# A change to a kernel

A Trainium2 kernel in raw Bass. Each change is traced through the code before it is run; then its result is given, and at the end why.

## The inputs

From the reference program:

~~~python
D_MODEL = 1024
BATCH = 1
SEQ = 256
DEPTH = 1
CHUNK = 64
Q_BLOCK = 128
SB_HEADS = 8
SB_HEAD_DIM = 64
SB_WIDTH = SB_HEADS * SB_HEAD_DIM
RW_HEADS = 8
RW_HEAD_DIM = 64
RW_WIDTH = RW_HEADS * RW_HEAD_DIM
W_LORA = 64
A_LORA = 64
G_LORA = 128
GN_EPS = RW_HEAD_DIM * 1e-5
N_BRANCH = 2
SB_COLS = 3 * SB_WIDTH
RW_COLS = 3 * RW_WIDTH + W_LORA + A_LORA + G_LORA
GATE_COLS = N_BRANCH * D_MODEL
IN_COLS = SB_COLS + RW_COLS + GATE_COLS
D_FF = ((8 * D_MODEL + 3 * 256 - 1) // (3 * 256)) * 256
RMS_EPS = 1e-6
D_MIX = D_MODEL
POOL_WIDTH = D_MIX // 4
POOL_WINDOWS = (2, 4, 8, 16)
N_POOL_GROUPS = len(POOL_WINDOWS)
POOL_GROUP_DIM = POOL_WIDTH // N_POOL_GROUPS
SSD_WIDTH = D_MIX - POOL_WIDTH
SSD_HEAD_DIM = 64
SSD_HEADS = SSD_WIDTH // SSD_HEAD_DIM
SSD_GROUPS = 4
SSD_HEADS_PER_GROUP = SSD_HEADS // SSD_GROUPS
SSD_STATE = 128
SSD_CONV = 4
SSD_CHUNK = 128
SSD_CONV_DIM = SSD_WIDTH + 2 * SSD_GROUPS * SSD_STATE
N_EXPERT_GROUPS = 4
EXPERTS_PER_GROUP = 8
TOP_K = 2
def setup_inputs(seed=0):
    out = dict(first_inputs(seed))
    for name, value in second_inputs(seed + 1).items():
        if name != "x":
            out[name + "_2"] = value
    return out
def setup_inputs(seed=0):
    import zlib
    import numpy as np
    out = dict(_drawn_inputs(seed))
    spreads = {}
    factors = {'lnx_b': 3.911, 'conv_b_2': 3.17, 'b_group_2': 8.0, 'b_router_2': 4.998, 'd_skip_2': 3.068}
    for name, (base, spread) in spreads.items():
        noise = np.random.default_rng([zlib.crc32(name.encode()), seed]).standard_normal(out[name].shape)
        drawn = base * np.exp(spread * noise) if base else spread * noise
        out[name] = __import__('jax').numpy.asarray(drawn.astype(out[name].dtype))
    for name, factor in factors.items():
        out[name] = (out[name] * factor).astype(out[name].dtype)
    return out
~~~

## The kernel

This version passes the check below. Parts that the changes do not touch are left out, as marked.

~~~python
import numpy as np
import concourse.bass as bass
from concourse import mybir
from contextlib import ExitStack
F32 = mybir.dt.float32
F32R = mybir.dt.float32r
U8 = mybir.dt.uint8
I32 = mybir.dt.int32
ALU = mybir.AluOpType
ACT = mybir.ActivationFunctionType
AX = mybir.AxisListType
P = 128
SEQ = 256
NT = SEQ // P
D = 1024
KD = D // P
HEADS = 8
DH = 64
WID = HEADS * DH
PAIRS = HEADS // 2
CH = 64
# ... lines 22 to 24 left out
KF = FF // P
# ... lines 26 to 36 left out
EXPERTS = 32
EG = 4
# ... lines 39 to 43 left out
CAP = 64
RING = 3
# ... lines 46 to 55 stand in the diff
        at += w
    return out, at
CONST, NCONST = const_layout()
def host_constants():
    c = np.zeros((P, NCONST), np.float32)
    i, j = np.arange(P)[:, None], np.arange(P)[None, :]
    same = (i // CH) == (j // CH)
    def put(name, v):
        a, b = CONST[name]
        c[:, a:b] = v
    put("ident", i == j)
    put("ones", 1.0)
# ... lines 68 to 74 stand in the diff
    a, b = CONST["head_sum"]
    s = np.zeros((P, PAIRS, HEADS), np.float32)
    t = np.zeros((P, PAIRS, P), np.float32)
# ... lines 78 to 86 left out
    put("thirty_second", 1.0 / 32)
    put("rev_group", np.tile(EG - np.arange(EG), NT)[None, :])
    put("rev_expert", np.tile(EXPERTS - np.arange(EXPERTS), NT)[None, :])
# ... lines 90 to 102 stand in the diff
    out = np.zeros((P, GRP, SEQ + P), np.float32)
    for g, w in enumerate(WINDOWS):
        band = ((s <= t) & (s > t - w)) / np.minimum(t + 1, w) - (s == t)
# ... lines 106 to 114 left out
def par_columns():
    out, block, at = {}, [], 0
# ... lines 117 to 123 left out
def ada_banks(turn):
    return ([("as", ADA_EARLY[turn - 1])] if turn else []) + ([("ad", ADA_EARLY[turn])] if turn < len(ADA_EARLY) else [])
def plan_banks():
    o = [("par", 0)] + [("hT", 0, kk) for kk in range(4)]
    for mm in RW_ORDER:
# ... lines 129 to 133 left out
    o += [("z", h) for h in range(HEADS)] + [("v", i) for i in range(NT)]
    o += [("tok", 0, a) for a in range(4)]
    for mm in range(2):
# ... lines 137 to 161 stand in the diff
    o += [("mg", dm) for dm in range(KD)]
    o += [("mo", i, n) for n in range(2) for i in range(NT)]
# ... lines 164 to 184 left out
ADA_EARLY = (0, 1, 2, 3, 4, 5, 10, 11)
# ... lines 186 to 188 left out
QTOK = 4 * SEQ
NORM1, RW, PROJ, PREP, TOKENS, WKV, GATES, MERGE, POST1, FFN, DOWN, PROJ2, CONV, SCAN, MIXED, MOE = range(16)
# ... lines 191 to 197 stand in the diff
    ("kT", QTOK, RW, TOKENS), ("vT", QTOK, RW, TOKENS), ("b", QTOK, PROJ, TOKENS),
# ... lines 199 to 209 stand in the diff
    ("fT", KF * SEQ, FFN, DOWN), ("fh", KF * SEQ, FFN, DOWN), *[(f"hrw{n}", SLOT, RW, (PROJ, PROJ, RW)[n]) for n in range(3)],
    ("hh0", KD * SEQ, RW, PROJ), ("hl0", KD * SEQ, RW, PROJ),
    *[(f"hi{n}", SLOT, GATES, PROJ2) for n in range(3)],
# ... lines 213 to 231 left out
PLACED = {
# ... lines 233 to 240 left out
    "oneT": 17472, "gate": 17728, "lg": 17792, "dif": 17920, "xn3": 17920, "gup": 18432, "kh": 18432,
    "gates3": 18432, "acs": 18432, "ea": 18480, "da": 18512, "dtmp": 18544, "dt": 18576, "parrow": 18944, "u": 18944,
    "vp": 19456, "hh0": 19456, "hi2": 19456, "ew2_5": 19968, "a": 21504, "btok": 21504, "ew2_0": 22016, "bh": 22528,
# ... lines 244 to 250 stand in the diff
    at = {name: (PLACED[name], PLACED[name] + w) for name, w, _, _ in BUFFERS}
    for a, _, first, last in BUFFERS:
# ... lines 253 to 258 left out
def build(nc, A, out):
    BANK = plan_banks()
    ctx = ExitStack()
    with ctx:
        sems = {}
        def S(name):
            if name not in sems:
                sems[name] = ctx.enter_context(nc.semaphore(name))
            return sems[name]
        start = {}
        def sb(name, shape, dt=F32):
            start[name] = -(-nc.sbuf_base // 32) * 32
            return ctx.enter_context(nc.sbuf_tensor(name, shape, dt))
# ... lines 272 to 278 stand in the diff
        small = sb("small", [P, 616])
        crowded = sb("crowded", [P, 1], I32)
# ... lines 281 to 284 left out
        bank = [ctx.enter_context(nc.psum_tensor(f"bank{b}", [P, 512], F32)) for b in range(8)]
        bank_full = [S(f"bank_full{b}") for b in range(8)]
        bank_free = [S(f"bank_free{b}") for b in range(8)]
        def K(name):
            a, b = CONST[name]
            return con[:, a:b]
# ... lines 291 to 298 stand in the diff
            assert at[0] <= 616
            return small[:, at[0] - w:at[0]]
        ss, ms, sd, rstd = ([tiny(4) for _ in range(7)] for _ in range(4))
        omu, total, pc, modc = tiny(14), tiny(16), tiny(16), tiny(48)
# ... lines 303 to 305 left out
        def B(name, *dims):
            a, b = where[name]
            ap = arena[:, a:b]
            if len(dims) == 1:
                return ap.rearrange("p (a b) -> p a b", a=dims[0])
            if len(dims) == 2:
                return ap.rearrange("p (a b c) -> p a b c", a=dims[0], b=dims[1])
            if len(dims) == 3:
                return ap.rearrange("p (a b c d) -> p a b c d", a=dims[0], b=dims[1], c=dims[2])
            return ap
        junk, first_junk, parrow, cb = B("junk"), B("first_junk"), B("parrow", NPAR), B("cb", KD)
        g1, g2, wua, gup, npost, fpost, fin = (B(n) for n in ("g1", "g2", "wua", "gup", "npost", "fpost", "fin"))
        xn = [B(f"xn{n}", NT) for n in range(4)]
        osb, gT, bon, tmp, bh, kh, kT, vT, bT = (B(n, 4) for n in ("osb", "gT", "bon", "tmp", "bh", "kh", "kT", "vT", "b"))
# ... lines 320 to 322 left out
        kr = B("kr", PAIRS, NT, 2)
        az, rz = B("az", HEADS), B("rz", HEADS)
        vp, zb = B("vp", NT, HEADS), B("zb", NT, HEADS)
# ... lines 326 to 332 stand in the diff
        mo, dno, fT, sil = B("mo", NT), B("dno", NT), B("fT", KF), B("sil", 2)
        hi, hi_rw = ([rounded(f"{b}_high{n}", [SLOT], "arena", where[f"{b}{n}"][0]) for n in range(3)] for b in ("hi", "hrw"))
# ... lines 335 to 354 left out
        one, oneT = rounded("one_r", [NT, 2 * P], "arena", where["one"][0]), rounded("one_turned", [SEQ], "arena", where["oneT"][0])
# ... lines 356 to 361 left out
        def write(pe, key):
            b, turn = BANK[key]
            if turn:
                pe.wait_ge(bank_free[b], turn)
            return bank[b]
        def full(key):
            return bank_full[BANK[key][0]], 1
        def filled(eng, key):
            b, turn = BANK[key]
            eng.wait_ge(bank_full[b], turn + 1)
            return bank[b]
        def free(key):
            return bank_free[BANK[key][0]], 1
        def drained(eng, key):
            b, turn = BANK[key]
            eng.wait_ge(bank_free[b], turn + 1)
# ... lines 378 to 386 left out
        for c, last in enumerate((("qk", 1), ("qk", 3), ("v", 1))):
# ... lines 388 to 420 left out
        for n, (key, parts, last) in enumerate(W):
# ... lines 422 to 567 left out
        def _(pe):
# ... lines 569 to 723 left out
            def ada_sum(c):
                drained(pe, ("ad", c))
                ps = write(pe, ("as", c))
                if c in SPREAD_CHUNKS:
                    o = 64 * (c % 2)
                    for k in range(KD):
                        last = mm(ps[o:o + 64, k:k + 1], modp[c][:, 64 * k:64 * k + 64], K("thirty_second")[:, 0:1],
                                  start=True, stop=True)
                elif c in COLUMN_CHUNKS:
                    for j in range(4):
                        last = mm(ps[:, j:j + 1], modp[c][:, j * P:(j + 1) * P], K("thirty_second")[:, 0:1],
                                  start=True, stop=True)
                else:
                    last = mm(ps[:, 0:512], K("thirty_second"), modp[c], start=True, stop=True)
                last.then_inc(*full(("as", c)))
            def ada(turn):
                if turn:
                    ada_sum(ADA_EARLY[turn - 1])
                if turn < len(ADA_EARLY):
                    ada_chunk(ADA_EARLY[turn])
# ... lines 744 to 767 left out
            for j in range(2):
                gate_ps = write(pe, ("ga", j))
                for h in range(4 * j, 4 * j + 4):
# ... lines 771 to 782 left out
                    mm(ps[:, SEQ:SEQ + P], K("neg_suffix"), rz[:, h, SEQ:SEQ + P], start=False, stop=True,
                       skip_group_check=True).then_inc(*full(("l", h)))
# ... lines 785 to 787 left out
            for p in range(PAIRS):
# ... lines 789 to 792 left out
                for h in range(2):
                    d = DH * h
                    n = 2 * p + h
                    mm(ps[d:d + DH, 0:SEQ], vtok[:, 0, n * DH:(n + 1) * DH], az[:, n, 0:SEQ], start=True, stop=False,
                       skip_group_check=True)
                    last = mm(ps[d:d + DH, P:SEQ], vtok[:, 1, n * DH:(n + 1) * DH], az[:, n, SEQ:SEQ + P],
                              start=False, stop=True, skip_group_check=True)
# ... lines 800 to 912 stand in the diff
                    last = mm(ps[:, h * SEQ:(h + 1) * SEQ], K("head_mean"), yT[:, 2 * j + h, :], start=True, stop=True)
# ... lines 914 to 926 left out
            def branch_out(dm, half):
                ps = write(pe, ("mg", dm)) if half == 0 else bank[BANK["mg", dm][0]]
                wkey, src = (("sb_out", (osb_hi, osb_lo)), ("rw_out", (orw_hi, orw_lo)))[half]
# ... lines 930 to 1310 left out
        def _(act):
# ... lines 1312 to 1436 left out
            def to_tokens(i):
                ps = filled(act, ("tok", i, 0))
                A_(zb[:, i, :, DH:P], ps[:, :].rearrange("p (h d) -> p h d", h=HEADS), ACT.Copy).then_inc(*free(("tok", i, 0)))
                ps = filled(act, ("tok", i, 1))
                A_(btok[:, i, :], ps[:, :], ACT.Copy).then_inc(*free(("tok", i, 1)))
# ... lines 1442 to 1451 left out
            def ada_rows(c):
                ps = filled(act, ("ad", c))
                dst, src = modp[c], ps[:, :]
                if c in SPREAD_CHUNKS:
                    dst, src = dst.rearrange("p (k q) -> p q k", k=KD), src.rearrange("p (q k) -> p q k", k=KD)
                A_(dst, src, ACT.Copy).then_inc(*free(("ad", c)))
            for p in range(PAIRS):
                if p == 2:
# ... lines 1460 to 1490 stand in the diff
            A_(hT_hi[3][:, :, :], hT[:, :, :], ACT.Copy).then_inc(S("h3_high"), 1)
# ... lines 1492 to 1495 left out
            A_(osb_hi[:, :, :], osb, ACT.Copy).then_inc(S("osb_high"), 1)
# ... lines 1497 to 1499 left out
            A_(nmr[0:HEADS, :], nmr[0:HEADS, :], ACT.Sqrt).then_inc(S("y_sd"), 1)
# ... lines 1501 to 1505 left out
            act.wait_ge(S("orw"), 1)
            A_(orw_hi[:, :, :], orw, ACT.Copy).then_inc(S("orw_high"), 1)
# ... lines 1508 to 1510 left out
            for dm in range(KD):
                act.wait_ge(S("merged"), dm + 1)
                A_(merged_hi[:, dm, :], gates[dm], ACT.Copy).then_inc(S("merged_high"), 1)
# ... lines 1514 to 1707 left out
            with act.Else():
                with act.Fori(0, EP) as it:
                    for x in range(2):
                        for i in range(NT):
                            act.wait_ge(S("hidden"), it * 8 + (4 * x + 2 * i + 2))
                            A_(sa[:, i, :], bank[4 + 2 * i][:, :], ACT.Silu).then_inc(S("sa"), 1)
                        for i in range(NT):
                            act.wait_ge(S("turns"), it * 4 + (2 * x + i + 1))
                            A_(acT[:, i, :, :], bank[4 + 2 * i][:, :].rearrange("p (f t) -> p f t", f=KE), ACT.Copy
                               ).then_inc(S("turned"), 1)
# ... lines 1718 to 1727 left out
            act.dma_start(out_tok[:, 1, 512:D], xres[:, 1, 512:D]).then_inc(S("stored"), 16)
        @block.gpsimd
        def _(pool):
            pool.wait_ge(S("csil"), 1)
            nc.gpsimd.tensor_copy(cb, csil.unsqueeze(2).to_broadcast([P, KD, 32])).then_inc(S("cb"), 1)
            strict = K("strict").unsqueeze(1).unsqueeze(1).to_broadcast([P, 4, 2, P])
# ... lines 1734 to 1736 left out
            for half in range(2):
                pool.wait_ge(S("att_ln"), half + 1)
                hs = slice(4 * half, 4 * half + 4)
                nc.gpsimd.tensor_tensor(rz[:, hs, :], rz[:, hs, :], az[:, hs, :], ALU.add).then_inc(S("att_sum"), 1)
                pool.wait_ge(S("att_sum"), half + 1)
                nc.gpsimd.tensor_tensor(diagonal(rz, half), diagonal(rz, half), strict, ALU.mult).then_inc(S("att_sp"), 1)
# ... lines 1743 to 1754 stand in the diff
            for c in range(KF // 2):
# ... lines 1756 to 1759 left out
        def _(dve):
# ... lines 1761 to 1766 left out
            def cast(ap, *shape):
                return ap.to_broadcast(list(shape))
            sq_seen = [0]
            def inverse_root(n, halves):
                sq_seen[0] += NT * halves
                dve.wait_ge(S("sq"), sq_seen[0])
                src = ss[n][:, 0:NT]
                if halves == 2:
                    v = ss[n].rearrange("p (i h) -> p i h", h=2)
                    link(V.tensor_tensor(ms[n][:, 0:NT], v[:, :, 0], v[:, :, 1], ALU.add))
                    src = ms[n][:, 0:NT]
                V.tensor_scalar(ms[n][:, 0:NT], src, 1.0 / D, EPS, ALU.mult, ALU.add).then_inc(S("ms"), 1)
                dve.wait_ge(S("sd"), WHOLE_NORM[n])
                link(V.reciprocal(rstd[n][:, 0:NT], sd[n][:, 0:NT]))
            def pre_norm(n, s, spread=False):
                inverse_root(n, 1)
                for i in range(NT):
                    dst, src = xn[s][:, i, :], xres[:, i, :]
                    if spread:
                        dst, src = dst.rearrange("t (k p) -> t k p", k=KD), src.rearrange("t (p k) -> t k p", k=KD)
# ... lines 1787 to 1872 left out
                    link(V.tensor_copy(lvl[:, :], B("lvlf")))
# ... lines 1874 to 1913 left out
            V.tensor_tensor(kr[:, :, :, 1, :], by_tile(rT), by_tile(aT), ALU.mult).then_inc(S("kr_r"), 1)
            dve.wait_ge(S("e_exc"), 1)
            V.scalar_tensor_tensor(kr[:, :, :, 0, :], by_tile(kkT), -1.0, by_tile(lw), ALU.mult, ALU.mult).then_inc(S("kr_k"), 1)
            dve.wait_ge(S("e_inv"), 1)
            V.tensor_tensor(bh, bT, tmp, ALU.mult)
            V.tensor_tensor(kh, kT, tmp, ALU.mult).then_inc(S("bk_hat"), 1)
            V.tensor_tensor(ch, cast(tot.unsqueeze(3), P, 4, 4, CH), ch, ALU.subtract).then_inc(S("to_end"), 1)
            dve.wait_ge(S("e_suf"), 1)
            V.tensor_tensor(bT, bT, cum, ALU.mult)
            V.tensor_tensor(kT, kT, cum, ALU.mult).then_inc(S("bk_bar"), 1)
# ... lines 1924 to 1937 left out
            def to_tokens(i):
# ... lines 1939 to 1946 stand in the diff
                V.tensor_scalar(az[:, h, :], ps[:, 0:384], 0.0, None, ALU.min).then_inc(*free(("l", h)))
# ... lines 1948 to 1954 stand in the diff
                    o, k0 = 64 * (c % 2), 8 * (c // 2)
                    V.tensor_tensor(modc[o:o + 64, k0:k0 + KD], ps[o:o + 64, 0:KD], b_perm[o:o + 64, k0 - 24:k0 - 24 + KD],
                                    ALU.add).then_inc(*free(("as", c)))
                elif c in COLUMN_CHUNKS:
                    V.tensor_tensor(modc[:, 4 * c:4 * c + 4], ps[:, 0:4], par("b_ada_2", 4 * c, 4), ALU.add).then_inc(*free(("as", c)))
                else:
                    g = (g1 if c < 6 else g2)[:, 512 * (c % 2):512 * (c % 2) + 512]
# ... lines 1962 to 2015 stand in the diff
                                ps[:, :].rearrange("p (a b) -> p a b", a=2), ALU.subtract).then_inc(*free(("m", j)))
# ... lines 2017 to 2023 left out
            V.tensor_scalar(nmr[0:HEADS, :], ps[0:HEADS, 0:SEQ], 1.0 / DH, GN_EPS, ALU.mult, ALU.add).then_inc(*free(("vn",)))
            dve.wait_ge(S("y_sd"), 1)
            V.reciprocal(nmr[0:HEADS, :], nmr[0:HEADS, :]).then_inc(S("y_inv"), 1)
# ... lines 2027 to 2040 left out
            V.tensor_tensor(orw, yT, gT, ALU.mult).then_inc(S("orw"), 1)
            dve.wait_ge(S("orw_high"), 1)
            V.tensor_tensor(orw_lo[:, :, :], orw, orw_hi[:, :, :].bitcast(F32), ALU.subtract).then_inc(S("orw_low"), 1)
# ... lines 2044 to 2324 left out
            V.tensor_tensor(one_flat, slot, of_quad(posq, 0), ALU.is_equal).then_inc(S("one"), 1)
# ... lines 2326 to 2348 left out
                    V.tensor_tensor(one_flat, slot, of_quad(posq, t), ALU.is_equal).then_inc(S("one"), 1)
# ... lines 2350 to 2458 left out
~~~

## The check

Each version is built for the chip and then run in the instruction-level simulator with its race detector on. The run must end, and the outputs must be finite and agree with the reference within bounds. A version can fail by a data race, a semaphore race, a deadlock, NaN or inf, wrong values, a read of memory that it has not written, or a refusal by the build. The simulator fills memory that was never written with NaN and refuses most reads of bytes that still belong to an earlier tile.

## Change 1, to the kernel above

~~~diff
--- before.py
+++ after.py
@@ -46,10 +46,10 @@
 LEVELS = 6
 NPAR = 3
 def const_layout():
-    names = [("ident", P), ("ones", P), ("neg_suffix", P), ("neg_ones", P), ("strict", P), ("gram_mask", 4 * P),
+    names = [("ident", P), ("ones", P), ("neg_suffix", P), ("neg_ones", P), ("strict", P), ("gram_mask", 4 * CH),
              ("head_block", P), ("head_mean", P), ("scan_reset", SEQ), ("head_sum", PAIRS * HEADS),
              ("head_spread", PAIRS * P), ("causal", P), ("after", P), ("thirty_second", P),
-             ("rev_group", NT * EG), ("rev_expert", NT * EXPERTS), ("slot", CAP)]
+             ("rev_group", NT * EG), ("rev_expert", NT * EXPERTS), ("slot", CAP), ("eye", CH)]
     at, out = 0, {}
     for n, w in names:
         out[n] = (at, at + w)
@@ -68,7 +68,9 @@
     put("neg_suffix", -1.0 * (i >= j))
     put("neg_ones", -1.0)
     put("strict", i < j)
-    put("gram_mask", np.concatenate([same & (i < j), same & (i <= j)] * 2, axis=1))
+    r, t = i % CH, np.arange(CH)[None, :]
+    put("gram_mask", np.concatenate([r < t, r <= t] * 2, axis=1))
+    put("eye", r == t)
     put("head_block", same)
     put("head_mean", same / DH)
     put("scan_reset", (np.arange(SEQ) % CH != 0)[None, :])
@@ -90,13 +92,13 @@
     put("slot", 1.0 + np.arange(CAP)[None, :])
     return c
 def host_level_masks():
-    i, j = np.arange(P)[:, None], np.arange(P)[None, :]
-    m = np.zeros((P, 2, LEVELS, P), np.float32)
+    i, j = np.arange(CH)[:, None], np.arange(CH)[None, :]
+    m = np.zeros((P // CH, CH, 2, LEVELS, CH), np.float32)
     for n in range(LEVELS):
         s = 1 << n
         low = (i // (2 * s) == j // (2 * s)) & ((i // s) % 2 == 1) & ((j // s) % 2 == 0)
-        m[:, 0, n] = low
-        m[:, 1, n] = low.T
+        m[:, :, 0, n] = low
+        m[:, :, 1, n] = low.T
     return m.reshape(P, -1)
 def host_bands():
     t, s = np.arange(SEQ)[None, :], np.arange(SEQ)[:, None]
@@ -137,25 +139,18 @@
         o += [("ga", mm)] + [("l", h) for h in range(4 * mm, 4 * mm + 4)]
     o += [("tok", 1, a) for a in range(4)]
     o += [("o", 0), ("o", 1)] + ada_banks(0) + [("o", 2), ("o", 3)]
-    ada = 1
-    for i in range(NT):
-        o += [("g", i, h) for h in range(HEADS)]
-        o += [("n", i, q) for q in range(2)]
-        for lv in range(1, LEVELS):
-            o += [("x", i, lv, q) for q in range(2)]
-            if lv % 2:
-                o += ada_banks(ada)
-                ada += 1
-            for q in range(2):
-                o += ([("d", i, lv, q)] if lv < LEVELS - 1 else []) + [("dt", i, lv, q)]
-        o += [("w1", i, q) for q in range(2)]
-        o += ada_banks(ada)
-        ada += 1
-        o += [("u", i, q) for q in range(2)]
-        if i == 0:
-            o += [("ry", 0), ("psi", 0), ("psi", 1), ("phi", 1), ("y", 0), ("s", 1)]
-        else:
-            o += [("ry", 1), ("psi", 2), ("phi", 2), ("s", 2), ("y", 1)]
+    both = [(i, q) for i in range(NT) for q in range(2)]
+    o += [("g", i, q, e) for i, q in both for e in range(2)] + ada_banks(1)
+    o += [("n", i, q) for i, q in both]
+    for lv in range(1, LEVELS):
+        o += [("x", i, lv, q) for i, q in both] + ada_banks(lv + 1)
+        for i, q in both:
+            o += ([("d", i, lv, q)] if lv < LEVELS - 1 else []) + [("dt", i, lv, q)]
+    o += [("w1", i, q) for i, q in both] + ada_banks(LEVELS + 1)
+    o += [("u", i, q) for i, q in both] + ada_banks(LEVELS + 2)
+    o += [("ry", 0, c) for c in range(2)] + [("psi", 0), ("psi", 1), ("phi", 1)]
+    o += [("ry", 1, c) for c in range(2)] + [("psi", 2), ("phi", 2)]
+    o += [("s", 1), ("y", 0, 0), ("y", 0, 1), ("s", 2), ("y", 1, 0), ("y", 1, 1)]
     o += [("m", mm) for mm in range(2)]
     o += [("ga", mm) for mm in range(2, 5)] + [("vn",)]
     o += [("ga", mm) for mm in range(5, 7)] + [("vb", mm) for mm in range(2)] + [("ga", 7)]
@@ -191,7 +186,7 @@
 BUFFERS = [
     ("junk", D, MERGE, MIXED), ("first_junk", D, NORM1, NORM1), ("parrow", NPAR * P, NORM1, RW), ("g1", D, PREP, MIXED), ("g2", D, PREP, MOE),
     ("wua", WID, NORM1, RW), ("gup", WID, NORM1, RW), ("cb", KD * 32, NORM1, MIXED), ("npost", D, MERGE, POST1),
-    ("xn0", NT * D, NORM1, NORM1), ("lvlf", 2 * LEVELS * P, NORM1, RW),
+    ("xn0", NT * D, NORM1, NORM1), ("lvlf", 2 * LEVELS * CH, NORM1, RW),
     ("osb", QTOK, TOKENS, MERGE), ("gT", QTOK, RW, GATES), ("bon", QTOK, PROJ, GATES),
     ("tmp", QTOK, RW, GATES), ("nmr", SEQ, RW, GATES),
     ("kr", 2 * QTOK, PROJ, WKV), ("bh", QTOK, PROJ, WKV), ("kh", QTOK, PROJ, WKV),
@@ -199,11 +194,11 @@
     ("rT", QTOK, RW, PROJ), ("lora", 2 * SEQ, RW, RW), ("a", QTOK, RW, PROJ), ("lw", QTOK, RW, PROJ),
     ("kk", QTOK, RW, PROJ), ("cum", QTOK, RW, PROJ), ("qk", 2 * QTOK, PROJ, TOKENS), ("v", NT * WID, PREP, TOKENS),
     ("az", HEADS * 384, PREP, TOKENS), ("rz", HEADS * 384, PREP, TOKENS),
-    ("vp", NT * HEADS * P, TOKENS, WKV), ("btok", NT * WID, TOKENS, WKV), ("ktok", NT * WID, TOKENS, WKV),
+    ("vp", NT * HEADS * DH, TOKENS, WKV), ("btok", NT * WID, TOKENS, WKV), ("ktok", NT * WID, TOKENS, WKV),
     ("zb", NT * HEADS * P, TOKENS, WKV),
-    ("modp", 2 * 512, TOKENS, GATES), ("gm", HEADS * 4 * P, WKV, WKV), ("dd", HEADS * P, WKV, WKV),
-    ("ddT", HEADS * P, WKV, WKV), ("xx", HEADS * P, WKV, WKV), ("up", HEADS * DH, WKV, WKV),
-    ("tk", HEADS * DH, WKV, WKV), ("phi", 2 * PAIRS * P, WKV, WKV), ("psi", 3 * PAIRS * P, WKV, WKV),
+    ("modp", 2 * 512, TOKENS, GATES), ("gm", NT * HEADS * 4 * CH, WKV, WKV), ("dd", NT * HEADS * CH, WKV, WKV),
+    ("ddT", NT * HEADS * CH, WKV, WKV), ("xx", NT * HEADS * CH, WKV, WKV), ("up", NT * HEADS * DH, WKV, WKV),
+    ("tk", NT * HEADS * DH, WKV, WKV), ("phi", 2 * PAIRS * DH, WKV, WKV), ("psi", 3 * PAIRS * DH, WKV, WKV),
     ("ry", QTOK, WKV, WKV), ("y", QTOK, WKV, GATES),
     ("orw", QTOK, GATES, MERGE), ("gates0", 4 * SEQ, TOKENS, POST1), *[(f"gates{n}", 4 * SEQ, GATES, POST1) for n in range(1, 4)],
     ("mo", NT * D, POST1, POST1), ("xn1", NT * D, POST1, FFN), ("fpost", D, FFN, DOWN),
@@ -244,7 +239,7 @@
     "cum": 23552, "gates0": 23552, "hh1": 23552, "dno": 23552, "wp": 23552, "sz": 24064, "xh": 24064, "tmp": 24576,
     "g1": 25600, "lw": 25600, "gtmp": 26112, "g2": 26624, "lvlf": 26624, "junk": 27648, "bon": 27648, "fin": 27648,
     "osb": 28672, "kk": 28672, "fpost": 28672, "ysq": 28672, "one": 28672, "acT": 29184, "modp": 29696, "xn1": 29696,
-    "xn2": 29696, "ew2_4": 30208, "kT": 30720, "tk": 30720, "orw": 30720, "ry": 31232, "sil": 31744, "cb": 32256,
+    "xn2": 29696, "ew2_4": 30208, "kT": 30720, "tk": 20480, "orw": 30720, "ry": 31232, "sil": 31744, "cb": 32256,
     "gateq": 32256, "rs": 32320, "nmr": 32512,
 }
 def place(limit):
@@ -272,7 +267,7 @@
         def rounded(name, shape, buffer, words=0):
             return nc.alloc_sbuf_tensor_at(name, [P] + shape, F32R, offset=start[buffer] + 4 * words)
         con = sb("con", [P, NCONST])
-        lvl = sb("lvl", [P, 2 * LEVELS * P], U8)
+        lvl = sb("lvl", [P, 2 * LEVELS * CH], U8)
         parcol = sb("parcol", [P, PARBLOCK[-1]])
         xres = sb("xres", [P, NT, D])
         hT = sb("hT", [P, KD, SEQ])
@@ -291,8 +286,8 @@
         def par(name, n=0, w=1):
             return parcol[:, PARCOL[name] + n:PARCOL[name] + n + w]
         def lmask(lv, turned):
-            m = lvl[:, (turned * LEVELS + lv) * P:(turned * LEVELS + lv + 1) * P]
-            return m.unsqueeze(1).to_broadcast([P, 4, P])
+            m = lvl[:, (turned * LEVELS + lv) * CH:(turned * LEVELS + lv + 1) * CH]
+            return m.unsqueeze(1).to_broadcast([P, 4, CH])
         at = [0]
         def tiny(w):
             at[0] += w
@@ -326,7 +321,7 @@
         btok, ktok = B("btok", NT), B("ktok", NT)
         modp = {c: (junk[:, 512 * (c % 2):512 * (c % 2) + 512] if c in ADA_LATE else B("modp", 2)[:, c % 2])
                 for c in ADA_EARLY + ADA_LATE}
-        gm, dd, ddT, xx, up, tk = (B(n, HEADS) for n in ("gm", "dd", "ddT", "xx", "up", "tk"))
+        gm, dd, ddT, xx, up, tk = (B(n, NT, HEADS) for n in ("gm", "dd", "ddT", "xx", "up", "tk"))
         phi, psi = B("phi", 2, PAIRS), B("psi", 3, PAIRS)
         ryT, yT, orw = B("ry", PAIRS), B("y", PAIRS), B("orw", PAIRS)
         gates = [B(f"gates{j // 4}", 4)[:, j % 4] for j in range(16)]
@@ -800,113 +795,137 @@
                 last.then_inc(*full(("o", p)))
             pe.wait_ge(S("bk_hat"), 1)
             pe.wait_ge(S("kr_r"), 1)
-            chunk = 1
-            for i in range(NT):
-                for h in range(HEADS):
-                    o, p = DH * (h % 2), h // 2
-                    ps = write(pe, ("g", i, h))
-                    right = kr[o:o + DH, p, i, :, :].rearrange("p s t -> p (s t)")
-                    mm(ps[:, 0:2 * P], bh[o:o + DH, p, i * P:(i + 1) * P], right, start=True, stop=True)
-                    mm(ps[:, 2 * P:4 * P], kh[o:o + DH, p, i * P:(i + 1) * P], right, start=True,
-                       stop=True).then_inc(*full(("g", i, h)))
-                def group(key, q, left, right):
-                    ps = write(pe, key)
-                    for j in range(4):
-                        last = mm(ps[:, j * P:(j + 1) * P], left(4 * q + j), right(4 * q + j), start=True, stop=True)
-                    last.then_inc(*full(key))
-                for q in range(2):
-                    for h in range(4):
-                        drained(pe, ("g", i, 4 * q + h))
-                    group(("n", i, q), q, lambda h: gm[:, h, 0:P], lambda h: ident)
-                for lv in range(1, LEVELS):
-                    for q in range(2):
-                        if lv == 1:
-                            drained(pe, ("n", i, q))
-                            pe.wait_ge(S("dt_first"), 2 * i + q + 1)
-                        else:
-                            drained(pe, ("d", i, lv - 1, q))
-                            drained(pe, ("dt", i, lv - 1, q))
-                        group(("x", i, lv, q), q, lambda h: gm[:, h, 0:P], lambda h: dd[:, h, :])
-                    if lv % 2:
-                        ada(chunk)
-                        chunk += 1
-                    for q in range(2):
-                        drained(pe, ("x", i, lv, q))
-                        if lv < LEVELS - 1:
-                            group(("d", i, lv, q), q, lambda h: ddT[:, h, :], lambda h: xx[:, h, :])
-                        group(("dt", i, lv, q), q, lambda h: xx[:, h, :], lambda h: ddT[:, h, :])
+            half = [slice(CH * c, CH * c + CH) for c in range(2)]
+            both = [(i, q) for i in range(NT) for q in range(2)]
+            CROSS = ((0, 0), (1, 1), (0, 1), (1, 0))
+            def grams(i, q):
+                ps = [write(pe, ("g", i, q, e)) for e in range(2)]
+                for a in range(2):
+                    p = 2 * q + a
+                    for n, src in enumerate((bh, kh)):
+                        for e, c in CROSS:
+                            w = slice(4 * CH * a + 2 * CH * n, 4 * CH * a + 2 * CH * (n + 1))
+                            last = mm(ps[e][half[c], w].rearrange("s (x t) -> s x t", x=2),
+                                      src[half[e], p, i * P + CH * c:i * P + CH * (c + 1)],
+                                      kr[half[e], p, i, :, half[c]], start=True, stop=True)
+                            if a == 1 and n == 1 and (e, c) in CROSS[2:]:
+                                last.then_inc(*full(("g", i, q, e)))
+            def group(key, q, left, right, w=CH):
+                ps = write(pe, key)
+                for j in range(4):
+                    for r in half:
+                        last = mm(ps[r, j * w:(j + 1) * w], left(4 * q + j, r), right(4 * q + j, r), start=True, stop=True)
+                last.then_inc(*full(key))
+            for i, q in both:
+                grams(i, q)
+            ada(1)
+            for i, q in both:
+                for e in range(2):
+                    drained(pe, ("g", i, q, e))
+                group(("n", i, q), q, lambda h, r: gm[r, i, h, 0:CH], lambda h, r: K("eye")[r, :])
+            for lv in range(1, LEVELS):
+                for i, q in both:
+                    if lv == 1:
+                        drained(pe, ("n", i, q))
+                        pe.wait_ge(S("dt_first"), 2 * i + q + 1)
+                    else:
+                        drained(pe, ("d", i, lv - 1, q))
+                        drained(pe, ("dt", i, lv - 1, q))
+                    group(("x", i, lv, q), q, lambda h, r: gm[r, i, h, 0:CH], lambda h, r: dd[r, i, h, :])
+                ada(lv + 1)
+                for i, q in both:
+                    drained(pe, ("x", i, lv, q))
+                    if lv < LEVELS - 1:
+                        group(("d", i, lv, q), q, lambda h, r: ddT[r, i, h, :], lambda h, r: xx[r, i, h, :])
+                    group(("dt", i, lv, q), q, lambda h, r: xx[r, i, h, :], lambda h, r: ddT[r, i, h, :])
+            for i in range(NT):
                 for a in range(4):
                     drained(pe, ("tok", i, a))
-                for q in range(2):
-                    group(("w1", i, q), q, lambda h: gm[:, h, 2 * P:3 * P], lambda h: vp[:, i, h, :])
-                ada(chunk)
-                chunk += 1
-                for q in range(2):
-                    drained(pe, ("w1", i, q))
-                    drained(pe, ("dt", i, LEVELS - 1, q))
-                    group(("u", i, q), q, lambda h: ddT[:, h, :], lambda h: zb[:, i, h, :])
+            for i, q in both:
+                group(("w1", i, q), q, lambda h, r: gm[r, i, h, 2 * CH:3 * CH], lambda h, r: vp[r, i, h, :])
+            ada(LEVELS + 1)
+            for i, q in both:
+                drained(pe, ("w1", i, q))
+                drained(pe, ("dt", i, LEVELS - 1, q))
+                group(("u", i, q), q, lambda h, r: ddT[r, i, h, :], lambda h, r: zb[r, i, h, :], P)
+            ada(LEVELS + 2)
+            def at(p):
+                return slice(p * CH, (p + 1) * CH)
+            def ry_of(i):
                 for q in range(2):
                     drained(pe, ("u", i, q))
-                ps = write(pe, ("ry", i))
+                ps = [write(pe, ("ry", i, c)) for c in range(2)]
+                for p in range(PAIRS):
+                    for c, e in CROSS:
+                        h = 2 * p + e
+                        last = mm(ps[c][half[e], at(p)], tk[half[c], i, h, :], gm[half[c], i, h, CH:2 * CH], start=True, stop=True)
+                        if p == PAIRS - 1 and (c, e) in CROSS[2:]:
+                            last.then_inc(*full(("ry", i, c)))
+            def psi_of(*chunks):
+                ps = {k: write(pe, ("psi", k)) for k in chunks}
+                for p in range(PAIRS):
+                    for n in range(2):
+                        for c, e in CROSS:
+                            for k in chunks:
+                                if k % 2 == c:
+                                    i, h = k // 2, 2 * p + e
+                                    left, right = ((btok, up[half[c], i, h, :]), (ktok, vp[half[c], i, h, :]))[n]
+                                    last = mm(ps[k][half[e], at(p)], left[half[c], i, h * DH:(h + 1) * DH], right,
+                                              start=(n == 0), stop=(n == 1))
+                                    if p == PAIRS - 1 and n == 1 and (c, e) in CROSS[2:]:
+                                        last.then_inc(*full(("psi", k)))
+            def phi_of(k):
+                i, c = k // 2, k % 2
+                ps = write(pe, ("phi", k))
                 for h in range(HEADS):
-                    o, p = DH * (h % 2), h // 2
-                    last = mm(ps[o:o + DH, p * P:(p + 1) * P], tk[:, h, :], gm[:, h, P:2 * P], start=True, stop=True)
-                last.then_inc(*full(("ry", i)))
-                def psi_of(c):
-                    r = slice(CH * (c % 2), CH * (c % 2) + CH)
-                    ps = write(pe, ("psi", c))
+                    last = mm(ps[half[h % 2], at(h // 2)], tk[half[c], i, h, :], btok[half[c], i, h * DH:(h + 1) * DH],
+                              start=True, stop=True)
+                last.then_inc(*full(("phi", k)))
+            def state(c):
+                drained(pe, ("s", c - 1) if c > 1 else ("psi", 0))
+                drained(pe, ("psi", c))
+                drained(pe, ("phi", c))
+                ps = write(pe, ("s", c))
+                for p in range(PAIRS):
+                    for r in half:
+                        last = mm(ps[r, at(p)], phi[r, c - 1, p, :], psi[r, c - 1, p, :], start=True, stop=True)
+                last.then_inc(*full(("s", c)))
+            def y_of(i):
+                ps = [write(pe, ("y", i, c)) for c in range(2)]
+                for c in range(2):
                     for p in range(PAIRS):
-                        f = slice(p * P, (p + 1) * P)
-                        mm(ps[:, f], btok[r, i, f], up[r, 2 * p:2 * p + 2, :].rearrange("p h d -> p (h d)"),
-                           start=True, stop=False)
-                        last = mm(ps[:, f], ktok[r, i, f], vp[r, i, 2 * p:2 * p + 2, 0:DH], start=False, stop=True)
-                    last.then_inc(*full(("psi", c)))
-                def phi_of(c):
-                    r = slice(CH * (c % 2), CH * (c % 2) + CH)
-                    ps = write(pe, ("phi", c))
+                        for n in range(2):
+                            for e in range(2):
+                                h = 2 * p + e
+                                left, n0 = ((up, CH), (vp, 3 * CH))[n]
+                                last = mm(ps[c][half[e], at(p)], left[half[c], i, h, :], gm[half[c], i, h, n0:n0 + CH],
+                                          start=(p == 0 and n == 0), stop=False, skip_group_check=True)
+                    if (i, c) == (0, 0):
+                        last.then_inc(*full(("y", i, c)))
+                for c in range(2):
+                    k = 2 * i + c
+                    if k == 0:
+                        continue
+                    drained(pe, ("ry", i, c))
+                    drained(pe, ("psi", 0) if k == 1 else ("s", k - 1))
                     for p in range(PAIRS):
-                        f = slice(p * P, (p + 1) * P)
-                        last = mm(ps[:, f], tk[r, 2 * p:2 * p + 2, :].rearrange("p h d -> p (h d)"), btok[r, i, f],
-                                  start=True, stop=True)
-                    last.then_inc(*full(("phi", c)))
-                def state(c):
-                    drained(pe, ("s", c - 1) if c > 1 else ("psi", 0))
-                    drained(pe, ("psi", c))
-                    pe.wait_ge(S("phi"), c)
-                    ps = write(pe, ("s", c))
-                    for p in range(PAIRS):
-                        last = mm(ps[:, p * P:(p + 1) * P], phi[:, c - 1, p, :], psi[:, c - 1, p, :], start=True, stop=True)
-                    last.then_inc(*full(("s", c)))
-                def y_of():
-                    ps = write(pe, ("y", i))
-                    for h in range(HEADS):
-                        o, p = DH * (h % 2), h // 2
-                        dst = ps[o:o + DH, p * P:(p + 1) * P]
-                        mm(dst, up[:, h, :], gm[:, h, P:2 * P], start=(p == 0), stop=False, skip_group_check=True)
-                        mm(dst, vp[:, i, h, 0:DH], gm[:, h, 3 * P:4 * P], start=False, stop=False, skip_group_check=True)
-                    drained(pe, ("ry", i))
-                    for c in (2 * i, 2 * i + 1):
-                        if c == 0:
-                            continue
-                        drained(pe, ("psi", 0) if c == 1 else ("s", c - 1))
-                        for p in range(PAIRS):
-                            t = slice(p * P + CH * (c % 2), p * P + CH * (c % 2) + CH)
-                            last = mm(ps[:, t], psi[:, c - 1, p, :], ryT[:, p, c * CH:(c + 1) * CH], start=False,
+                        for r in half:
+                            last = mm(ps[c][r, at(p)], psi[r, k - 1, p, :], ryT[r, p, k * CH:(k + 1) * CH], start=False,
                                       stop=True, skip_group_check=True)
-                    last.then_inc(*full(("y", i)))
-                if i == 0:
-                    psi_of(0)
-                    psi_of(1)
-                    phi_of(1)
-                    y_of()
-                    state(1)
-                else:
-                    psi_of(2)
-                    phi_of(2)
-                    state(2)
-                    y_of()
-            for i in range(NT):
-                drained(pe, ("y", i))
+                    last.then_inc(*full(("y", i, c)))
+            ry_of(0)
+            psi_of(0, 1)
+            phi_of(1)
+            ry_of(1)
+            psi_of(2)
+            phi_of(2)
+            state(1)
+            y_of(0)
+            state(2)
+            y_of(1)
+            for i in range(NT):
+                for c in range(2):
+                    drained(pe, ("y", i, c))
             for j in range(2):
                 ps = write(pe, ("m", j))
                 for h in range(2):
@@ -1460,31 +1479,29 @@
                     ada_rows(0)
                 ps = filled(act, ("o", p))
                 A_(osb[:, p, :], ps[:, 0:SEQ], ACT.Copy).then_inc(*free(("o", p)))
-            c = 1
-            for i in range(NT):
-                for lv in range(1, LEVELS):
-                    for q in range(2):
-                        ps = filled(act, ("x", i, lv, q))
-                        A_(xx[:, 4 * q:4 * q + 4, :], ps[:, :].rearrange("p (h t) -> p h t", h=4), ACT.Copy
-                           ).then_inc(*free(("x", i, lv, q)))
-                    if lv % 2:
-                        if c < len(ADA_EARLY):
-                            ada_rows(ADA_EARLY[c])
-                        c += 1
-                for q in range(2):
-                    ps = filled(act, ("w1", i, q))
-                    A_(zb[:, i, 4 * q:4 * q + 4, 0:DH], ps[:, :].rearrange("p (h t) -> p h t", h=4)[:, :, 0:DH], ACT.Copy
-                       ).then_inc(*free(("w1", i, q)))
-                if c < len(ADA_EARLY):
-                    ada_rows(ADA_EARLY[c])
-                c += 1
-                for q in range(2):
-                    ps = filled(act, ("u", i, q))
-                    v = ps[:, :].rearrange("p (h t) -> p h t", h=4)
-                    A_(up[:, 4 * q:4 * q + 4, :], v[:, :, 0:DH], ACT.Copy)
-                    A_(tk[:, 4 * q:4 * q + 4, :], v[:, :, DH:P], ACT.Copy).then_inc(*free(("u", i, q)))
-                ps = filled(act, ("y", i))
-                A_(yT[:, :, i * P:(i + 1) * P], ps[:, :].rearrange("p (h t) -> p h t", h=4), ACT.Copy).then_inc(*free(("y", i)))
+            both = [(i, q) for i in range(NT) for q in range(2)]
+            def four(ps, w):
+                return ps[:, 0:4 * w].rearrange("p (h t) -> p h t", h=4)
+            ada_rows(ADA_EARLY[1])
+            for lv in range(1, LEVELS):
+                for i, q in both:
+                    ps = filled(act, ("x", i, lv, q))
+                    A_(xx[:, i, 4 * q:4 * q + 4, :], four(ps, CH), ACT.Copy).then_inc(*free(("x", i, lv, q)))
+                ada_rows(ADA_EARLY[lv + 1])
+            for i, q in both:
+                ps = filled(act, ("w1", i, q))
+                A_(zb[:, i, 4 * q:4 * q + 4, 0:DH], four(ps, CH), ACT.Copy).then_inc(*free(("w1", i, q)))
+            ada_rows(ADA_EARLY[LEVELS + 1])
+            for i, q in both:
+                ps = filled(act, ("u", i, q))
+                v = four(ps, P)
+                A_(up[:, i, 4 * q:4 * q + 4, :], v[:, :, 0:DH], ACT.Copy)
+                A_(tk[:, i, 4 * q:4 * q + 4, :], v[:, :, DH:P], ACT.Copy).then_inc(*free(("u", i, q)))
+            for i in range(NT):
+                for c in range(2):
+                    ps = filled(act, ("y", i, c))
+                    t = i * P + CH * c
+                    A_(yT[:, :, t:t + CH], four(ps, CH), ACT.Copy).then_inc(*free(("y", i, c)))
             for j in range(2):
                 drained(act, ("m", j))
             A_(tmp, yT, ACT.Square).then_inc(S("y_sq"), 1)
@@ -1743,12 +1760,11 @@
             for half in range(2):
                 pool.wait_ge(S("att_x"), half + 1)
                 nc.gpsimd.tensor_tensor(diagonal(az, half), diagonal(az, half), strict, ALU.mult).then_inc(S("att_w"), 1)
-            eye = K("ident").unsqueeze(1).to_broadcast([P, HEADS, P])
-            for i in range(NT):
-                for key in [("o", p) for p in range(PAIRS)] if i == 0 else [("y", 0)]:
-                    drained(pool, key)
-                nc.gpsimd.tensor_copy(dd, eye).then_inc(S("eye"), 1)
-                nc.gpsimd.tensor_copy(ddT, eye).then_inc(S("eye"), 1)
+            eye = K("eye").unsqueeze(1).to_broadcast([P, NT * HEADS, CH])
+            for p in range(PAIRS):
+                drained(pool, ("o", p))
+            for x in (dd, ddT):
+                nc.gpsimd.tensor_copy(x.rearrange("p i h t -> p (i h) t"), eye).then_inc(S("eye"), 1)
             for dm in range(KD):
                 drained(pool, ("mg", dm))
                 nc.gpsimd.tensor_tensor(gates[dm], gates[dm], gates[KD + dm], ALU.add).then_inc(S("merged"), 1)
@@ -1939,8 +1955,7 @@
                 ps = filled(dve, ("tok", i, 2))
                 V.tensor_copy(ktok[:, i, :], ps[:, :]).then_inc(*free(("tok", i, 2)))
                 ps = filled(dve, ("tok", i, 3))
-                V.memset(vp[:, i, :, DH:P], 0.0)
-                V.tensor_copy(vp[:, i, :, 0:DH], ps[:, :].rearrange("p (h d) -> p h d", h=HEADS)).then_inc(*free(("tok", i, 3)))
+                V.tensor_copy(vp[:, i, :, :], ps[:, :].rearrange("p (h d) -> p h d", h=HEADS)).then_inc(*free(("tok", i, 3)))
             to_tokens(0)
             for h in range(HEADS):
                 ps = filled(dve, ("l", h))
@@ -1948,7 +1963,8 @@
             to_tokens(1)
             def heads4(ps):
                 return ps[:, :].rearrange("p (h t) -> p h t", h=4)
-            blocks = cast(K("head_block").unsqueeze(1), P, PAIRS, P)
+            def four(ps):
+                return ps[:, 0:4 * CH].rearrange("p (h t) -> p h t", h=4)
             def ada_sum(c):
                 ps = filled(dve, ("as", c))
                 if c in SPREAD_CHUNKS:
@@ -1962,54 +1978,67 @@
                     V.tensor_tensor(g, g, ps[:, :], ALU.add).then_inc(*free(("as", c)))
             dve.wait_ge(S("gate_in"), 48)
             dve.wait_ge(S("pc"), 1)
-            c = 1
-            for i in range(NT):
-                for h in range(HEADS):
-                    ps = filled(dve, ("g", i, h))
-                    V.tensor_tensor(gm[:, h, :], ps[:, :], K("gram_mask"), ALU.mult).then_inc(*free(("g", i, h)))
-                dve.wait_ge(S("eye"), 2 * i + 2)
-                for q in range(2):
+            both = [(i, q) for i in range(NT) for q in range(2)]
+            gram_mask = cast(K("gram_mask").unsqueeze(1), P, 2, 4 * CH)
+            for i, q in both:
+                for e in range(2):
+                    ps = filled(dve, ("g", i, q, e))
+                    V.tensor_tensor(gm[:, i, 4 * q + e:4 * q + 4:2, :], ps[:, :].rearrange("p (a t) -> p a t", a=2), gram_mask,
+                                    ALU.mult).then_inc(*free(("g", i, q, e)))
+            ada_sum(ADA_EARLY[0])
+            dve.wait_ge(S("eye"), 2)
+            for i, q in both:
+                hs = slice(4 * q, 4 * q + 4)
+                ps = filled(dve, ("n", i, q))
+                V.copy_predicated(dd[:, i, hs, :], lmask(0, 0), four(ps)).then_inc(*free(("n", i, q)))
+                for e in range(2):
+                    drained(dve, ("g", i, q, e))
+                V.copy_predicated(ddT[:, i, hs, :], lmask(0, 1), gm[:, i, hs, 0:CH]).then_inc(S("dt_first"), 1)
+            for lv in range(1, LEVELS):
+                ada_sum(ADA_EARLY[lv])
+                for i, q in both:
                     hs = slice(4 * q, 4 * q + 4)
-                    ps = filled(dve, ("n", i, q))
-                    V.copy_predicated(dd[:, hs, :], lmask(0, 0), heads4(ps)).then_inc(*free(("n", i, q)))
-                    drained(dve, ("g", i, 4 * q + 3))
-                    V.copy_predicated(ddT[:, hs, :], lmask(0, 1), gm[:, hs, 0:P]).then_inc(S("dt_first"), 1)
-                for lv in range(1, LEVELS):
-                    if lv % 2:
-                        ada_sum(ADA_EARLY[c - 1])
-                        c += 1
-                    for q in range(2):
-                        hs = slice(4 * q, 4 * q + 4)
-                        if lv < LEVELS - 1:
-                            ps = filled(dve, ("d", i, lv, q))
-                            V.copy_predicated(dd[:, hs, :], lmask(lv, 0), heads4(ps)).then_inc(*free(("d", i, lv, q)))
-                        ps = filled(dve, ("dt", i, lv, q))
-                        V.copy_predicated(ddT[:, hs, :], lmask(lv, 1), heads4(ps)).then_inc(*free(("dt", i, lv, q)))
-                ada_sum(ADA_EARLY[c - 1])
-                c += 1
-                ps = filled(dve, ("ry", i))
-                V.tensor_tensor(ryT[:, :, i * P:(i + 1) * P], heads4(ps), kr[:, :, i, 1, :], ALU.add).then_inc(*free(("ry", i)))
-                for k in (2 * i, 2 * i + 1):
-                    if k == 3:
-                        continue
-                    ps = filled(dve, ("psi", k))
-                    V.tensor_tensor(psi[:, k], heads4(ps), blocks, ALU.mult).then_inc(*free(("psi", k)))
-                k = i + 1
+                    if lv < LEVELS - 1:
+                        ps = filled(dve, ("d", i, lv, q))
+                        V.copy_predicated(dd[:, i, hs, :], lmask(lv, 0), four(ps)).then_inc(*free(("d", i, lv, q)))
+                    ps = filled(dve, ("dt", i, lv, q))
+                    V.copy_predicated(ddT[:, i, hs, :], lmask(lv, 1), four(ps)).then_inc(*free(("dt", i, lv, q)))
+            ada_sum(ADA_EARLY[LEVELS])
+            ada_sum(ADA_EARLY[LEVELS + 1])
+            def ry_out(i):
+                for c in range(2):
+                    ps = filled(dve, ("ry", i, c))
+                    t = i * P + CH * c
+                    V.tensor_tensor(ryT[:, :, t:t + CH], four(ps), kr[:, :, i, 1, CH * c:CH * c + CH], ALU.add
+                                    ).then_inc(*free(("ry", i, c)))
+            def psi_out(k):
+                ps = filled(dve, ("psi", k))
+                V.tensor_copy(psi[:, k], four(ps)).then_inc(*free(("psi", k)))
+            def phi_out(k):
                 ps = filled(dve, ("phi", k))
-                V.tensor_tensor(phi[:, k - 1], heads4(ps), blocks, ALU.mult).then_inc(*free(("phi", k)))
-                drained(dve, ("phi", k))
                 for p in range(PAIRS):
-                    ins = V.scalar_tensor_tensor(phi[:, k - 1, p, :], K("ident"), pc[:, 4 * p + k:4 * p + k + 1],
-                                                 phi[:, k - 1, p, :], ALU.mult, ALU.add)
-                ins.then_inc(S("phi"), 1)
+                    ins = V.scalar_tensor_tensor(phi[:, k - 1, p, :], K("eye"), pc[:, 4 * p + k:4 * p + k + 1],
+                                                 ps[:, p * CH:(p + 1) * CH], ALU.mult, ALU.add)
+                ins.then_inc(*free(("phi", k)))
+            def state_out(k):
                 ps = filled(dve, ("s", k))
                 drained(dve, ("psi", k))
-                V.tensor_tensor(psi[:, k], psi[:, k], heads4(ps), ALU.add).then_inc(*free(("s", k)))
+                V.tensor_tensor(psi[:, k], psi[:, k], four(ps), ALU.add).then_inc(*free(("s", k)))
+            ry_out(0)
+            psi_out(0)
+            psi_out(1)
+            phi_out(1)
+            ry_out(1)
+            psi_out(2)
+            phi_out(2)
+            state_out(1)
+            state_out(2)
             for c in (2, 3):
                 drained(dve, ("as", c))
             V.tensor_scalar(modc[:, 8:16], modc[:, 8:16], 1.0, None, ALU.add).then_inc(S("mod"), 1)
             for i in range(NT):
-                drained(dve, ("y", i))
+                for c in range(2):
+                    drained(dve, ("y", i, c))
             for j in range(2):
                 ps = filled(dve, ("m", j))
                 V.tensor_tensor(yT[:, 2 * j:2 * j + 2, :], yT[:, 2 * j:2 * j + 2, :],
~~~

### Trace

1. The hunks, in order.
- Constants: `gram_mask` 512→256 columns, new `eye` of 64; level masks per 64-row half.
- `plan_banks`: keys `g(i,q,e)`, `ry(i,c)`, `y(i,c)`; both token tiles interleaved, ada turns 1..8.
- `BUFFERS`: `gm` 4096, `dd`/`ddT`/`xx` 1024, `up`/`tk` 1024 (were 512), `phi` 512, `psi` 768, `vp` 1024; `tk` moves to 20480. `lvl` and `lmask` take 64 columns.
- PE: 64×64 matmuls. ACT: copies for both tiles. Pool: one eye fill. DVE: `vp` without zero padding, semaphore `phi` gone.

2. Space. `gm` is 2·8·256 = 4096 words, equal to 8·512. `vp` covers 19456–20480, `tk` 20480–21504, and `btok` starts at 21504, so the three abut exactly. Before this, `vp` covered that whole range from TOKENS. `up` grows by 512 words and its placement is not printed; `phi` and `psi` give back 1280. The overlap test in `place` is also unprinted. The later tenant `hi2` from 19456 had to follow `vp` reads in the last `y`; `tk` is last read in `phi_of(2)`, which is earlier.

3. Grams. Bank `ps[e]`, head h = 2(2q+a)+e, columns 256a+128n, the pair x=2 each 64 wide: 512 columns filled. DVE stores them at heads `4 * q + e:4 * q + 4:2`, giving 4q+e and 4q+e+2, with `a` as the outer dimension. That matches. Is every bank's increment on its last matmul? CROSS as (e,c) ends with (0,1) for e=0 and (1,0) for e=1, and the test `a == 1 and n == 1` picks one matmul per bank. Each bank receives only row tile e, so no two row tiles meet in it. The mask row index r = i%64 is right for both halves.

4. Inversion. `n` transposes `gm[r,...]` against `K("eye")[r, :]`; both operands share partitions r. `eye` reaches 2 once, DVE waits for 2 once, and Pool fills `dd` and `ddT` only after all `o` banks are drained. `ddT`'s first write reads `gm` after `drained` on both e. PE waits `dt_first` for 1, 2, 3, 4, matching the order of `both`. At lv=3, `x` waits for d and dt of lv 2; ACT overwrites `xx` only after `x(3)` is full, and the matmuls reading the old `xx` were issued earlier. The Trainium skill's tensor-engine page says MATMULs complete in program order, so those reads are finished. At lv=5, `d` is skipped in plan, PE and DVE alike.

5. Ada turns. PE does `ada(1)`, `ada(2..6)`, `ada(7)`, `ada(8)`; turn 8 has only a sum, since the tuple has 8 entries. ACT copies entry 0 in the `o` loop, entry 1, entries 2..6 in the levels, and 7 after `w1`. DVE sums 0, then 1..5, then 6 and 7. At lv=1 PE's sum needs entry 1 copied, which ACT does before its level loop. Entry k overwrites the `modp` slot of k−2; `ad` k is issued after sum k−1, so sum k−2 has finished.

6. Bank reuse. The assignment loop is left out. Assuming a cycle of eight: number g 0–7, as 8, ad 9, n 10–13, x 14–17, as 18, ad 19, d/dt from 20. x at 16 needs `as` 8, which DVE frees before `n`; 17 needs `ad` 9, freed by ACT before `x`. In the tail, w1 0–3, as/ad 4–5, u 6–9, as 10, ry 11–12, psi 13–14, phi 15, ry 16–17, psi 18, phi 19, s 20, y 21–22, s 23, y 24–25. Bank 23 needs phi(1), 24 needs ry(1,0), both freed by DVE before `state_out(1)`. No cycle appears.

7. `w1` and `u`. `vp` is 64 wide and ACT copies `four(ps, CH)` into `zb[..., 0:DH]`; the removed zero half was only ever ignored. `u` uses width 128, four heads make 512, and ACT splits it with `four(ps, P)`. All `tok` banks of both tiles are drained first, so the `DH:P` half of `zb`, `vp`, `btok` and `ktok` are written.

8. `psi`. For k=0 the last matmul is (0,1), for k=1 it is (1,0); for `psi_of(2)` only c=0 runs. Could a start clear an open sum? n=0 starts on quadrants e, n=1 adds there; between them only the other e touches that bank. The PSUM page gives the zero region as the bank times the quadrants written, so e=1's start leaves e=0's bits alone.

9. `phi`, `state`. DVE adds `eye*pc` to `ps` directly: one PSUM tensor input, output in SBUF, which is legal. The increment sits on the fourth instruction and PE waits `drained(pe, ("phi", c))`, replacing `S("phi")`. `state(2)` waits `s(1)`, so `psi[1]` is updated. Head blocks are diagonal, so separate 64×64 products equal the former masked ones.

10. `y`. Each e has its start at p=0, n=0; p>0 finds clear bits and overwrites, n=1 adds. For (0,0) the increment comes on the last c=0 matmul before c=1 begins. It never gets a stop, but `last_mm` changes nothing on the hardware, and the earlier version also left chunk 0's columns without one, under `skip_group_check=True`. Chunk 1 reads `psi[0]` after its drain and `ryT` after `ry(0,1)`; tile 1 reads `psi[1]` and `psi[2]` after `s(1)` and `s(2)`.

11. Row tiles in one bank. `group` and `state` send row tile r to quadrants r: different quadrants, which measured clean for pairs of different engines; for two row tiles the stricter vendor wording speaks of the bank. In `y_of`, bank 1 gets row tile 1 into half 0, then one matmul later row tile 0 into half 0. No completion wait separates these two by design; the `ry` and `psi` drains may already be satisfied. This is a possible PSUM collision on silicon. PE order still gives the right sum, and whether the simulator models this overlap is not shown.

12. Names. `at` and `half` become PE locals; the printed PE lines use neither earlier. Remaining users of `("y", i)` in the printed parts are converted in PE, ACT and DVE.

13. Weighing. Values, waits and bank order close. What stays open is the row-tile change in `y_of` and the unprinted place of `up`. The riskiest new access is `tk` at 20480, closed by `vp` shrinking to 1024 words. The forecast is a pass, with a PSUM conflict in `y_of` as the likeliest failure.

Verdict before the run: it passes the check (chance of passing: 77 in 100).

### Result

The version failed with a data race.

~~~text
PsumBankConflict: PSUM bank conflict (core 0): PE WRITE(bank4) and the earlier PE WRITE(bank4) both use PSUM bank 4, partitions 0-31, and nothing orders them: the earlier instruction is PE instruction #1520 and engine PE is only synchronized with PE instructions through #1441. PSUM collision: two Tensor Engine matmuls from different row tiles (stationary operands at SBUF partitions 64 and 0, tiling mode 64x64) write the same PSUM bank quadrant (partitions 0-63 and 0-63) without ordering. The PE array runs different row tiles of one tiling mode concurrently; on trn2 this is NRT error 1004 (PSUM_COLLISION) at 4 or more fp32 columns per matmul and silently wrong sums at 1-2 columns.
Prior Instruction I-2496 :  PE Matmult out=[dt.float32@bank4_set+192:[[512, 64], [1, 64]]] in=[dt.float32@arena_set+2131648:[[33248, 64], [1, 64]], dt.float32@arena_set+2147712:[[33248, 64], [1, 64]]] start_tensor_calc=False stop_tensor_calc=False tile_size=(64, 64) tile_position=(64, 0) 
Current Instruction I-2500 :  PE Matmult wait:S[bank_free3]>=20 out=[dt.float32@bank4_set:[[512, 64], [1, 64]]] in=[dt.float32@arena_set+31296:[[33248, 64], [1, 64]], dt.float32@arena_set+6144:[[33248, 64], [1, 64]]] start_tensor_calc=False stop_tensor_calc=True tile_size=(64, 64) tile_position=(0, 0) 
~~~

## Trying a fix

Step 11 found this in `y_of`: I-2496, at tile position (64, 0), fills the columns at +192 of bank4; I-2500, at (0, 0) with `stop_tensor_calc=True`, is the first `psi` product there. A completion wait between the two loops is missing, for both tiles.

~~~diff
--- before.py
+++ after.py
@@ -903,4 +903,6 @@
                     if (i, c) == (0, 0):
                         last.then_inc(*full(("y", i, c)))
+                last.then_inc(S("y_local"), 1)
+                pe.wait_ge(S("y_local"), i + 1)
                 for c in range(2):
                     k = 2 * i + c
~~~

After the loops `last` is the final c=1 matmul, which carries no other increment, and matmuls complete in order, so waits for 1 and then 2 cover every local product of each tile. The PE waits only on work already issued, so no deadlock arises. One semaphore replaces the removed `phi`. Open risks are the never-stopped sum of `("y", 0, 0)` and a fault in later or left-out placements that this message hid. Chance of passing: 84 in 100.

The patched version passed the check.

The pass confirms that a completion wait before the second loop of `y_of` orders the reported pair; no run isolates the crossings of tile 1, and the patched version was not run on a chip. It cures the fault. At i=1 the c=0 `psi` products also wait for the local products of c=1, which they do not need, so that overlap is given up; an increment and a wait per `("y", 1, c)` bank would keep it.

## Why change 1 failed

The rule is in the Trainium skill's PSUM page: TensorE writes from different row tiles of one tiling mode into one bank × quadrant need synchronization by software. PE queue order does not supply it. At 64 columns a chip would be harmed too, with error 1004.

Before the change, the inside products read `up[:, h, :]` and `vp[:, i, h, 0:DH]`, and the later ones read `psi[:, c - 1, p, :]`. All spanned 128 partitions, so no second row tile met them in the bank.

The trace in hindsight. Step 11 reached the exact spot, "one matmul later row tile 0 into half 0", and saw that the drains might already be satisfied, yet the forecast was a pass. Two assumptions went unchecked. "Whether the simulator models this overlap is not shown" left the race detector's silence as a possibility, although the check lists data races. "PE order still gives the right sum" has no support: the PSUM page measures error 1004 at 4 or more fp32 columns and wrong sums at 1-2, so program order does not protect this pair.

The step also stopped at one direction. For i=1, c=0 the inside products from row tile 0 write both halves, and the k=2 product with `r = half[1]` follows from row tile 64; k=3 repeats the reported crossing. The failing run's message names an earlier pair, and the patched version puts its wait before both of these, though no run tested them alone.

The printed `left[half[c], ...]` against `psi[r, ...]`, both into `ps[c]`, was enough to decide. Step 13 did name a PSUM conflict in `y_of` as the likeliest failure, but it called `tk` the riskiest new access. The patched version passed with `tk` at its new place and `up` at its new size.

To carry over. When full-height matmuls are split into smaller row tiles, list for each PSUM bank quadrant the row tiles that write it. Where the row tile changes between two writes of one tiling mode to one quadrant, in one accumulation or in two and at the same or at other columns, require that the later write waits for the completion of the earlier one. The wait may be on a semaphore incremented by the earlier matmul itself or by a later one that completes after it, or on a drain that itself waited for such an increment. PE program order and drains of older banks do not order that pair.
